# A change to a kernel

A Trainium2 kernel in Tile for eight cores. Each change is traced through the code before it is run; then its result is given, and at the end why.

## The inputs

From the reference program:

~~~python
D_MODEL = 1024
BATCH = 1
SEQ = 2048
DEPTH = 1
D_MIX = D_MODEL
D_CONV = D_MIX // 2
CONV_GROUPS = 8
CONV_WIDTH = 3
D_DELTA = D_MIX - D_CONV
DN_HEADS = 4
DN_HEAD_DIM = D_DELTA // DN_HEADS
DN_CONV_WIDTH = 4
DN_CHUNK = 64
N_GROUPS = 4
EXPERTS_PER_GROUP = 8
N_EXPERTS = N_GROUPS * EXPERTS_PER_GROUP
TOP_K = 2
D_EXPERT = D_MODEL // 4
MOE_BLOCK = 128
LN_EPS = 1e-5
RMS_EPS = 1e-6
DEEP_ALPHA = (2 * DEPTH) ** 0.25
DEEP_BETA = (8 * DEPTH) ** -0.25
IN_SPLITS = [D_CONV, D_CONV, D_CONV, 3 * D_DELTA, D_DELTA, DN_HEADS, DN_HEADS]
D_IN = sum(IN_SPLITS)
kernel_name = "hymba_conv_gdn_hiermoe_deepnorm_adaln"
_drawn_inputs = setup_float32
def setup_float32(seed: int = 0) -> dict:
    key = jax.random.key(0)
    ks = jax.random.split(key, 24)
    f32 = jnp.float32
    nrm = lambda k, shape, s: jax.random.normal(k, shape, f32) * s
    dt = jnp.exp(jax.random.uniform(ks[10], (DEPTH, DN_HEADS), f32, math.log(1e-3), math.log(1e-1)))
    return {
        "x": nrm(ks[0], (BATCH, SEQ, D_MODEL), 1.0),
        "c": nrm(ks[1], (BATCH, D_MODEL), 1.0),
        "w_ada": nrm(ks[2], (DEPTH, D_MODEL, 6 * D_MODEL), D_MODEL ** -0.5),
        "b_ada": nrm(ks[3], (DEPTH, 6 * D_MODEL), 0.01),
        "w_in": nrm(ks[4], (DEPTH, D_MODEL, D_IN), D_MODEL ** -0.5),
        "conv_w": nrm(ks[5], (DEPTH, CONV_WIDTH, D_CONV), CONV_WIDTH ** -0.5),
        "conv_norm_w": 1.0 + nrm(ks[6], (DEPTH, D_CONV), 0.01),
        "dn_conv_w": nrm(ks[7], (DEPTH, DN_CONV_WIDTH, 3 * D_DELTA), DN_CONV_WIDTH ** -0.5),
        "dn_A_log": jnp.log(jax.random.uniform(ks[8], (DEPTH, DN_HEADS), f32, 1.0, 16.0)),
        "dn_dt_bias": dt + jnp.log(-jnp.expm1(-dt)),
        "dn_norm_w": 1.0 + nrm(ks[9], (DEPTH, DN_HEAD_DIM), 0.01),
        "w_out": nrm(ks[11], (DEPTH, D_MIX, D_MODEL), D_MIX ** -0.5 * DEEP_BETA),
        "ln1_g": 1.0 + nrm(ks[12], (DEPTH, D_MODEL), 0.01),
        "ln1_b": nrm(ks[13], (DEPTH, D_MODEL), 0.01),
        "w_grp": nrm(ks[14], (DEPTH, D_MODEL, N_GROUPS), D_MODEL ** -0.5),
        "b_grp": nrm(ks[15], (DEPTH, N_GROUPS), 0.01),
        "w_exp": nrm(ks[16], (DEPTH, D_MODEL, N_EXPERTS), D_MODEL ** -0.5),
        "b_exp": nrm(ks[17], (DEPTH, N_EXPERTS), 0.01),
        "w_gate": nrm(ks[18], (DEPTH, N_EXPERTS, D_MODEL, D_EXPERT), D_MODEL ** -0.5),
        "w_up": nrm(ks[19], (DEPTH, N_EXPERTS, D_MODEL, D_EXPERT), D_MODEL ** -0.5),
        "w_down": nrm(ks[20], (DEPTH, N_EXPERTS, D_EXPERT, D_MODEL), D_EXPERT ** -0.5 * DEEP_BETA),
        "ln2_g": 1.0 + nrm(ks[21], (DEPTH, D_MODEL), 0.01),
        "ln2_b": nrm(ks[22], (DEPTH, D_MODEL), 0.01),
    }
def setup_float32(seed=0):
    import zlib
    import numpy as np
    out = dict(_drawn_inputs(seed))
    spreads = {}
    factors = {'b_ada': 3.171,
     'conv_norm_w': 8.0,
     'dn_norm_w': 8.0,
     'ln1_g': 3.837,
     'ln1_b': 3.66,
     'b_grp': 33.462,
     'b_exp': 8.0,
     'ln2_g': 30.684,
     'ln2_b': 31.103}
    for name, (base, spread) in spreads.items():
        noise = np.random.default_rng([zlib.crc32(name.encode()), seed]).standard_normal(out[name].shape)
        drawn = base * np.exp(spread * noise) if base else spread * noise
        out[name] = __import__('jax').numpy.asarray(drawn.astype(out[name].dtype))
    for name, factor in factors.items():
        out[name] = (out[name] * factor).astype(out[name].dtype)
    return out
def setup_inputs():
    return {k: jnp.asarray(v).astype(jnp.bfloat16) for k, v in setup_float32(0).items()}
~~~

## The kernel

This version passes the check below. Parts that the changes do not touch are left out, as marked.

~~~python
# ... lines 1 to 18 stand in the diff
    t = [(i == j), (i <= j)]
# ... lines 20 to 26 left out
def kernel(tc, ins, outs):
# ... lines 28 to 30 left out
    c16 = nc.inline_tensor(tab.astype(np.float16), name="c16tab")
    c32 = nc.inline_tensor(np.ascontiguousarray(tab[:, :256]), name="c32tab")
    hmask = nc.inline_tensor(np.repeat((np.arange(8) > 0).astype(np.float32)[:, None], 128, 1), name="hmasktab")
    V, S, G, T = nc.vector, nc.scalar, nc.gpsimd, nc.tensor
    def mm(o, l, r, start=True, stop=True):
        return T.matmul(o, l, r, start=start, stop=stop)
# ... lines 37 to 50 stand in the diff
        per = top.enter_context(tc.sbuf_pool(name="persist", bufs=1))
        psp = top.enter_context(tc.psum_pool(name="ps", bufs=8))
        def ps(dt=F32, n=512):
# ... lines 54 to 64 stand in the diff
        blk64 = K16[:, 9 * 128:1280]
        ident32, triu32 = K32[:, 0:128], K32[:, 128:256]
        identb = per.tile([128, 128], BF, name="identb")
        ones32 = per.tile([128, 128], F32, name="ones32")
        onesb = per.tile([128, 128], BF, name="onesb")
        modT = per.tile([128, 8, 6], F32, name="modT")
# ... lines 71 to 95 stand in the diff
                ap = ins[nm][0]
                ap = ap.rearrange("t (m p) -> (t m) p", p=128) if len(ap.shape) == 2 else ap.rearrange("(m p) -> m p", p=128)
                prow_at[nm] = rows
                S.dma_start(out=prow[rows:rows + r, :], in_=ap)
# ... lines 100 to 115 stand in the diff
            cs = p1.tile([8, 128], F32, name="cs")
            S.activation(cs[:], crow[:], ACT.Exp, scale=-1.0)
# ... lines 118 to 120 left out
            V.tensor_tensor(cs3[:], crow[:], cs[:], ALU.mult)
            pc = ps()
            cT = p1.tile([128, 8], F16, name="cT")
# ... lines 124 to 146 stand in the diff
            for k in range(8):
                T.transpose(pxh[:, 4 * k:4 * k + 3], xh[:, k * 128:(k + 1) * 128], identb[0:3, 0:3])
# ... lines 149 to 160 left out
            for k in range(8):
                src = px[k // 4][:, (k % 4) * 256:(k % 4) * 256 + 256]
                if k % 3 == 2:
                    S.activation(hT[:, k, 4:260], src, ACT.Identity, bias=modT48[:, k:k + 1], scale=s1p[:, k:k + 1])
# ... lines 165 to 176 stand in the diff
                return p1.tile([128, 2, 4], dt, name=name)
            aexp = p1.tile([128, 4], F32, name="aexp")
            sa, sb_, sg, beta, gc, ge, egc, eend, ekend, scv, scw = [sc(n) for n in ("sa", "sb_", "sg", "beta", "gc", "ge", "egc", "eend", "ekend", "scv", "scw")]
# ... lines 180 to 192 left out
            pg = ps()
# ... lines 194 to 197 left out
            V.tensor_copy(gcf, pg[:, 0:8])
            V.tensor_copy(gef, pg[:, 8:16])
            S.activation(egc[:], gc[:], ACT.Exp)
# ... lines 201 to 215 stand in the diff
                        mm(pr[:, (h2 * 2 + c) * 128:(h2 * 2 + c + 1) * 128], sg[:, c, h:h + 1].to_broadcast([128, 128]), triu32)
# ... lines 217 to 223 left out
                sl = slice(hp * 2, hp * 2 + 2)
# ... lines 225 to 228 left out
            def conv_silu(col0, dw0, dst, hp):
                raw = wk.tile([128, 2, 260], F16, name="raw", bufs=3)
                for i in range(2):
# ... lines 232 to 234 left out
                    S.copy(raw[:, i, 1:260], p[:, 0:259])
                pcv = ps()
                for i in range(2):
# ... lines 238 to 248 stand in the diff
                V.tensor_tensor(sq[:], f, f, ALU.mult)
# ... lines 250 to 257 stand in the diff
            for hp in range(2):
                conv_silu(1536, 0, qT, hp)
            for hp in range(2):
                conv_silu(2560, 8, vT, hp)
            for hp in range(2):
# ... lines 263 to 269 stand in the diff
                    h, c = hp * 2 + i // 2, i % 2
                    kk_ = kT[:, h, c * 128:c * 128 + 128]
                    mm(p[:, i * 128:i * 128 + 128], kk_, kk_)
# ... lines 273 to 278 stand in the diff
                return t[:, hp * 2:hp * 2 + 2].rearrange("p h c t -> p (h c) t")
            Tc = [None, None]
            Uc = [None, None]
            for lv in range(7):
                for hp in range(2):
# ... lines 284 to 296 left out
                    else:
# ... lines 298 to 306 left out
                        if lv < 6:
                            pt = ps()
                            for i in range(4):
                                o = pt[:, i * 128:i * 128 + 128]
                                mm(o, Z[:, i], Tc[hp][:, i], True, False)
# ... lines 312 to 318 stand in the diff
                for i in range(4):
                    h, c = hp * 2 + i // 2, i % 2
                    T.transpose(pv[:, i * 128:i * 128 + 128], vT[:, h, c * 128:c * 128 + 128], ident)
                    T.transpose(pv[:, 512 + i * 128:640 + i * 128], kT[:, h, c * 128:c * 128 + 128], ident)
# ... lines 323 to 333 stand in the diff
                    for i in range(2):
                        mm(p[:, i * 256:i * 256 + 256], Uc[hp][:, q * 2 + i], vkb[:, hp * 4 + q * 2 + i, :])
                    (S.copy if q else V.tensor_copy)(uw[:, hp * 4 + q * 2:hp * 4 + q * 2 + 2].rearrange("p a b -> p (a b)"), p[:])
# ... lines 337 to 346 left out
            for hp in range(2):
# ... lines 348 to 353 left out
                for i in range(4):
                    h, c = hp * 2 + i // 2, i % 2
                    u = hp * 4 + i
                    V.scalar_tensor_tensor(AT[:, u], ident, eend[:, c, h:h + 1], pa[:, i * 128:i * 128 + 128], ALU.mult, ALU.subtract)
                    b = pb[i // 2]
                    o = (i % 2) * 256
# ... lines 360 to 378 stand in the diff
            for hp in range(2):
# ... lines 380 to 383 left out
                V.tensor_tensor(GT[:, hp * 4:hp * 4 + 4].rearrange("p a b -> p (a b)"), qd[:, hp * 2:hp * 2 + 2].rearrange("p h t -> p (h t)"), p[:], ALU.subtract)
            zz = p1.tile([128, 4, 256], F16, name="zz", tag="dec16")
            for hp in range(2):
# ... lines 387 to 394 stand in the diff
                    m = mp * 2 + i
# ... lines 396 to 413 left out
                blkb = p1.tile([128, 128], BF, name="blkb")
                if mp == 0:
                    V.tensor_copy(blkb[:], blk64)
# ... lines 417 to 447 stand in the diff
                po = ps()
                for i in range(4):
# ... lines 450 to 453 left out
                    mm(o, Sin[:, c, h, :], GT[:, u, :], False, True)
                sq = wk.tile([128, 512], BF, name="sq")
                S.activation(sq[:], po[:], ACT.Square)
# ... lines 457 to 526 stand in the diff
        msk = p1.tile([128, 2, 32], F16, name="msk")
        for c in range(2):
# ... lines 529 to 547 stand in the diff
                T.transpose(pt[:, k * 128:k * 128 + 128], n16[:, c, k * 128:k * 128 + 128], ident)
# ... lines 549 to 590 left out
        OHa = p1.tile([128, 4, 16, CAP], F16, name="OHa", tag="OH")
# ... lines 592 to 598 stand in the diff
        lft = p1.tile([128, 2, 32], F32, name="lft")
        ovc = p1.tile([128, 1], F32, name="ovc")
        V.tensor_scalar(lft[:], pos[:], float(CAP), None, ALU.is_gt)
# ... lines 602 to 607 left out
        for j in range(4):
# ... lines 609 to 619 left out
            with tc.collective(replica_groups=G8, shared_outs=[rx[j]], sems=1) as cc:
                i0 = cc.remote_dma_broadcast_einops(rx[j], sx[:], remote_sem=cc.sems[0], rearrange="R p S k a -> S p R k a")
                cc.wait_inc(cc.sems[0], i0, acquire=[rx[j]])
# ... lines 623 to 632 left out
        for c in range(2):
            V.tensor_tensor(acc[:, c], n16[:, c], ag, ALU.mult)
            V.tensor_tensor(acc[:, c], acc[:, c], ab, ALU.add)
        for j in range(4):
            hid = wk.tile([128, 2, IT, 8, 16], F16, name="hid")
# ... lines 638 to 655 stand in the diff
                cc.wait_inc(cc.sems[0], i0, acquire=[yr[j]])
        nov = nc.values_load(ovi[0:1, 0:1], min_val=0, max_val=128)
        with tc.If(nov > 0):
# ... lines 659 to 661 left out
            with tc.For_i(0, 32, 1) as e:
                we = p1.tile([128, 6144], BF, name="we", tag="rx")
                for w, nm in enumerate(("w_gate", "w_up", "w_down")):
                    kk = 2 if w == 2 else 8
# ... lines 666 to 668 left out
                hid = wk.tile([128, 2, 256], F16, name="hidf")
                for f in range(2):
                    pg, pu = ps(), ps()
                    for q, p in ((0, pg), (1, pu)):
                        for k in range(8):
# ... lines 674 to 680 stand in the diff
                        p = ps()
                        for f in range(2):
                            o = 4096 + f * 1024 + hf * 512
                            mm(p[:], hid[:, f, c * 128:c * 128 + 128], we[:, o:o + 512], f == 0, f == 1)
                        tf = wk.tile([128, 512], F32, name="tf", bufs=1)
                        sl = slice(hf * 512, hf * 512 + 512)
# ... lines 687 to 693 stand in the diff
            for hf in range(2):
                sl = slice(hf * 512, hf * 512 + 512)
# ... lines 696 to 702 left out
            mv = wk.tile([128, 2], F32, name="mv")
            V.bn_aggr(mv[:], st[:].rearrange("p a b -> p (a b)"))
            rstd = wk.tile([128, 1], F32, name="rstd")
            rsqrt(rstd[:], mv[:, 1:2], epst[:, 1:2], rstd[:])
# ... lines 707 to 713 stand in the diff
~~~

## The check

Each version is built for the chip and then run in the instruction-level simulator with its race detector on. The run must end, and the outputs must be finite and agree with the reference within bounds. A version can fail by a data race, a semaphore race, a deadlock, NaN or inf, wrong values, a read of memory that it has not written, or a refusal by the build. The simulator fills memory that was never written with NaN and refuses most reads of bytes that still belong to an earlier tile. Tile gives a tile its slot at its first write; tiles of one tag take their slots in the order in which the code first writes them, while other ready work may be reordered; a deadlock over slots is found when the kernel is built.

## Change 1, to the kernel above

~~~diff
--- before.py
+++ after.py
@@ -1,18 +1,15 @@
 import numpy as np
 from concourse import mybir
 import concourse.bass as bass
+from concourse.libnrt import CoreAddress, get_dma_mask_from_physical, logical_to_physical_core_id
 F32, F16, BF = mybir.dt.float32, mybir.dt.float16, mybir.dt.bfloat16
 ALU, ACT = mybir.AluOpType, mybir.ActivationFunctionType
-AXES = ("core_a", "core_b", "hbm")
 G8 = [list(range(8))]
 CAP = 48
 ALPHA = 2.0 ** 0.25
 LN_EPS, RMS_EPS = 1e-5, 1e-6
 def input_shard_spec():
-    return {
-        "w_ada": (None, None, AXES),
-        "b_ada": (None, AXES),
-    }
+    return {}
 def const_tables():
     i = np.arange(128)[:, None]
     j = np.arange(128)[None, :]
@@ -37,14 +34,11 @@
     def rsqrt(o, i, eps, tmp, scale=1.0):
         S.activation(tmp, i, ACT.Ln, bias=eps, scale=scale)
         S.activation(o, tmp, ACT.Exp, scale=-0.5)
-    def silu_e(o, p, th):
+    def silu(o, p, th):
         S.activation(th, p, ACT.Exp, scale=-1.0)
-        V.tensor_scalar(th, th, 1.0, 0.5, ALU.add, ALU.mult)
+        V.tensor_scalar_add(th, th, 1.0)
         V.reciprocal(th, th)
         V.tensor_tensor(o, th, p, ALU.mult)
-    def silu(o, p, th):
-        S.activation(th, p, ACT.Tanh, scale=0.5)
-        V.scalar_tensor_tensor(o, th, 1.0, p, ALU.add, ALU.mult)
     from contextlib import ExitStack
     top = ExitStack()
     with top:
@@ -54,11 +48,10 @@
             return psp.tile([128, n], dt, name="ps", tag="ps")
         S.preload_act_table_set("natural_log_exp_and_others")
         epst = per.tile([128, 3], F32, name="epst")
-        V.memset(epst[:, 2:3], 4 * RMS_EPS)
+        V.memset(epst[:, 2:3], LN_EPS / ALPHA ** 2)
         V.memset(epst[:, 0:1], RMS_EPS)
         V.memset(epst[:, 1:2], LN_EPS)
         pid = nc.sync.partition_id()
-        pid_v = nc.vector.partition_id()
         K16 = per.tile([128, 11 * 128 + CAP], F16, name="K16")
         K32 = per.tile([128, 256], F32, name="K32")
         ident, triu = K16[:, 0:128], K16[:, 128:256]
@@ -71,25 +64,30 @@
         modT48 = modT[:].rearrange("p r i -> p (r i)")
         prm = per.tile([128, 128], F32, name="prm")
         xt = per.tile([128, 2, 1024], BF, name="xt")
-        w_out = per.tile([128, 8, 1024], BF, name="w_out", tag="w_out")
+        wo16 = per.tile([128, 8, 1024], F16, name="wo16", tag="wo16")
+        wt = [per.tile([128, 6144], BF, name=f"wt{g}", tag=f"wt{g}") for g in range(4)]
         wr = per.tile([128, 8, 36], BF, name="wr")
         yT = per.tile([128, 8, 256], F16, name="yT")
         with tc.sbuf_pool(name="ph1", bufs=1) as p1, tc.sbuf_pool(name="wk", bufs=2) as wk:
             prow = p1.tile([128, 128], BF, name="prow")
             crow = p1.tile([8, 128], BF, name="crow")
-            brow = p1.tile([6, 128], BF, name="brow")
-            wada = p1.tile([128, 8, 768], BF, name="wada", tag="big16")
-            xh = p1.tile([3, 1024], BF, name="xh", tag="ex")
-            win = p1.tile([128, 8, 3592], BF, name="win")
+            browA = p1.tile([2, 128], BF, name="browA")
+            browB = p1.tile([4, 128], BF, name="browB")
+            wadaA = p1.tile([128, 8, 256], BF, name="wadaA", tag="hT")
+            wadaB = p1.tile([128, 8, 512], BF, name="wadaB", tag="vkuw")
+            xh = p1.tile([3, 1024], BF, name="xh", tag="Lm")
+            wz = p1.tile([128, 8, 520], BF, name="wz")
             alog = p1.tile([128, 2, 4], BF, name="alog")
             hm = p1.tile([128, 1], F32, name="hm")
-            S.dma_start(out=crow[:], in_=ins["c"][0].rearrange("(k p) -> k p", p=128))
-            S.dma_start(out=K16[:], in_=c16[:, :])
-            S.dma_start(out=brow[:], in_=ins["b_ada"][0].rearrange("(k p) -> k p", p=128))
+            nc.sync.dma_start(out=crow[:], in_=ins["c"][0].rearrange("(k p) -> k p", p=128))
             wav = ins["w_ada"][0].rearrange("(k p) n -> p k n", p=128)
-            for h in range(2):
-                nc.sync.dma_start(out=wada[:, 4 * h:4 * h + 4, :], in_=wav[:, 4 * h:4 * h + 4, :])
-            S.dma_start(out=K32[:], in_=c32[:, :])
+            nc.sync.dma_start(out=wadaA[:], in_=wav[:, :, bass.ds(pid * 256, 256)])
+            nc.sync.dma_start(out=browA[:], in_=ins["b_ada"][0, bass.ds(pid * 256, 256)].rearrange("(k p) -> k p", p=128))
+            S.dma_start(out=K16[:, 0:256], in_=c16[:, 0:256])
+            for c in range(2):
+                nc.sync.dma_start(out=xt[:, c, :], in_=ins["x"][0, bass.ds(pid * 256 + c * 128, 128), :])
+            nc.sync.dma_start(out=xh[:], in_=ins["x"][0, bass.ds((pid * 256 + 2045) % 2048, 3), :])
+            nc.sync.dma_start(out=hm[:], in_=hmask[bass.ds(pid, 1), :].rearrange("o p -> p o"))
             rows = 0
             prow_at = {}
             for nm, r in (("conv_w", 12), ("dn_conv_w", 48), ("conv_norm_w", 4), ("dn_norm_w", 1), ("ln1_g", 8), ("ln1_b", 8), ("ln2_g", 8), ("ln2_b", 8)):
@@ -100,16 +98,17 @@
                 rows += r
             for i, nm in enumerate(("dn_A_log", "dn_dt_bias")):
                 S.dma_start(out=alog[:, i, :], in_=ins[nm][0:1, :].to_broadcast([128, 4]))
-            for c in range(2):
-                nc.sync.dma_start(out=xt[:, c, :], in_=ins["x"][0, bass.ds(pid * 256 + c * 128, 128), :])
-            nc.sync.dma_start(out=xh[:], in_=ins["x"][0, bass.ds((pid * 256 + 2045) % 2048, 3), :])
-            nc.sync.dma_start(out=hm[:], in_=hmask[bass.ds(pid, 1), :].rearrange("o p -> p o"))
             wiv = ins["w_in"][0].rearrange("(k p) n -> p k n", p=128)
-            for a, b in ((3072, 3592), (1536, 2048), (2048, 2560), (2560, 3072), (512, 1024), (1024, 1536), (0, 512)):
-                nc.sync.dma_start(out=win[:, :, a:b], in_=wiv[:, :, a:b])
-            nc.sync.dma_start(out=w_out[:], in_=ins["w_out"][0].rearrange("(k p) n -> p k n", p=128))
-            nc.sync.dma_start(out=wr[:, :, 0:4], in_=ins["w_grp"][0].rearrange("(k p) n -> p k n", p=128))
-            nc.sync.dma_start(out=wr[:, :, 4:36], in_=ins["w_exp"][0].rearrange("(k p) n -> p k n", p=128))
+            def wcol(col):
+                if col >= 3072:
+                    return wz, col - 3072
+                g = (2, 3, 0, 1)[col // 768]
+                return wt[g][:].rearrange("p (k n) -> p k n", k=8), col % 768
+            def load_win(a, b):
+                t, o = wcol(a)
+                nc.sync.dma_start(out=t[:, :, o:o + b - a], in_=wiv[:, :, a:b])
+            load_win(2048, 2304)
+            load_win(2304, 2560)
             V.memset(ones32[:], 1.0)
             V.memset(onesb[:], 1.0)
             V.tensor_copy(identb[:], ident)
@@ -124,23 +123,45 @@
             mm(pc[:, 0:8], cs3[:], ident[0:8, 0:8])
             V.tensor_copy(cT[:], pc[:, 0:8])
             pm = ps()
-            mm(pm[:, 0:6], brow[:], identb[0:6, 0:6], True, False)
+            mm(pm[:, 0:2], browA[:], identb[0:2, 0:2], True, False)
             for kk in range(8):
-                for i in range(6):
-                    mm(pm[:, i:i + 1], wada[:, kk, i * 128:(i + 1) * 128], cT[:, kk:kk + 1], False, kk == 7 and i == 5)
+                for i in range(2):
+                    mm(pm[:, i:i + 1], wadaA[:, kk, i * 128:(i + 1) * 128], cT[:, kk:kk + 1], False, kk == 7 and i == 1)
             mymod = p1.tile([128, 6], F32, name="mymod")
-            V.tensor_copy(mymod[:], pm[:, 0:6])
-            with tc.collective(replica_groups=G8, shared_outs=[modT[:]], sems=1) as cc:
-                inc = cc.remote_dma_broadcast_einops(modT[:], mymod[:], remote_sem=cc.sems[0], repeat="R p f -> S p R f")
-                cc.wait_inc(cc.sems[0], inc, acquire=[modT[:]])
+            modA = per.tile([128, 8, 2], F32, name="modA")
+            modB = per.tile([128, 8, 4], F32, name="modB")
+            V.tensor_copy(mymod[:, 0:2], pm[:, 0:2])
+            with tc.collective(replica_groups=G8, shared_outs=[modA[:]], sems=1) as cc:
+                inc = cc.remote_dma_broadcast_einops(modA[:], mymod[:, 0:2], remote_sem=cc.sems[0], repeat="R p f -> S p R f")
+                cc.wait_inc(cc.sems[0], inc, acquire=[modA[:]])
+            mA = modA[:].rearrange("p r i -> p (r i)")
+            mB = modB[:].rearrange("p r i -> p (r i)")
+            V.tensor_copy(modT48[:, 0:16], mA)
+            V.tensor_copy(wz[0:1, 0, 0:1], mA[0:1, 0:1])
+            nc.sync.dma_start(out=wz[:], in_=wiv[:, :, 3072:3592])
+            load_win(1536, 2048)
+            load_win(2560, 3072)
+            S.dma_start(out=K16[:, 256:], in_=c16[:, 256:])
+            S.dma_start(out=K32[:], in_=c32[:, :])
+            nc.sync.dma_start(out=wadaB[:], in_=wav[:, :, bass.ds(2048 + pid * 512, 512)])
+            nc.sync.dma_start(out=browB[:], in_=ins["b_ada"][0, bass.ds(2048 + pid * 512, 512)].rearrange("(k p) -> k p", p=128))
+            load_win(512, 768)
+            load_win(768, 1024)
+            load_win(1024, 1536)
+            load_win(0, 512)
+            nc.sync.dma_start(out=wr[:, :, 0:4], in_=ins["w_grp"][0].rearrange("(k p) n -> p k n", p=128))
+            nc.sync.dma_start(out=wr[:, :, 4:36], in_=ins["w_exp"][0].rearrange("(k p) n -> p k n", p=128))
             pp = ps()
             mm(pp[:, 0:rows], prow[0:rows, :], identb[0:rows, 0:rows])
             V.tensor_copy(prm[:, 0:rows], pp[:, 0:rows])
             at = prow_at
             diag = p1.tile([128, 60, 128], BF, name="diag")
             for n in list(range(12, 60)) + list(range(12)):
-                G.tensor_scalar_mul(diag[:, n, :], identb[:], prm[:, n:n + 1])
-            hT = p1.tile([128, 8, 260], F16, name="hT")
+                if n % 3:
+                    V.tensor_scalar(diag[:, n, :], identb[:], prm[:, n:n + 1], None, ALU.mult)
+                else:
+                    S.activation(diag[:, n, :], identb[:], ACT.Copy, scale=prm[:, n:n + 1])
+            hT = p1.tile([128, 8, 260], F16, name="hT", tag="hT")
             s1p = p1.tile([128, 8], F32, name="s1p")
             V.tensor_scalar_add(s1p[:], modT48[:, 8:16], 1.0)
             pxh = ps(BF, 1024)
@@ -165,12 +186,13 @@
                 else:
                     V.tensor_scalar(hT[:, k, 4:260], src, s1p[:, k:k + 1], modT48[:, k:k + 1], ALU.mult, ALU.add)
             def inproj(o, col):
+                w, q = wcol(col)
                 for k in range(8):
-                    mm(o, win[:, k, col:col + 128], hT[:, k, 1:260], k == 0, k == 7)
+                    mm(o, w[:, k, q:q + 128], hT[:, k, 1:260], k == 0, k == 7)
             pba = ps()
             for c in range(2):
                 for k in range(8):
-                    mm(pba[:, c * 8:c * 8 + 8], hT[:, k, 4 + c * 128:132 + c * 128], win[:, k, 3584:3592], k == 0, k == 7)
+                    mm(pba[:, c * 8:c * 8 + 8], hT[:, k, 4 + c * 128:132 + c * 128], wz[:, k, 512:520], k == 0, k == 7)
             ba = p1.tile([128, 2, 8], F32, name="ba")
             V.tensor_copy(ba[:], pba[:, 0:16].rearrange("p (c e) -> p c e", c=2))
             def sc(name, dt=F32):
@@ -201,15 +223,14 @@
             S.activation(eend[:], ge[:], ACT.Exp)
             V.tensor_tensor(ekend[:], ge[:], gc[:], ALU.subtract)
             S.activation(ekend[:], ekend[:], ACT.Exp)
-            V.tensor_scalar_mul(scv[:], beta[:], 0.5)
             V.tensor_tensor(scw[:], beta[:], egc[:], ALU.mult)
             dec16 = p1.tile([128, 4, 2, 128], F16, name="dec16")
             decT16 = p1.tile([128, 4, 2, 128], F16, name="decT16")
             erow = p1.tile([128, 4, 256], F16, name="erow")
             for hp in range(2):
                 pr = ps()
-                dec = wk.tile([128, 2, 2, 128], F32, name="dec", bufs=1)
-                decT = wk.tile([128, 2, 2, 128], F32, name="decT", bufs=1)
+                dec = wk.tile([128, 2, 2, 128], F32, name="dec", tag="th")
+                decT = wk.tile([128, 2, 2, 128], F32, name="decT", tag="th")
                 for h2 in range(2):
                     h = hp * 2 + h2
                     for c in range(2):
@@ -238,11 +259,11 @@
                     m = hp * 2 + i
                     for tap in range(4):
                         mm(pcv[:, i * 256:i * 256 + 256], diag[:, 12 + tap * 12 + dw0 + m, :], raw[:, i, 1 + tap:257 + tap], tap == 0, tap == 3)
-                th = wk.tile([128, 512], F32, name="th")
+                th = wk.tile([128, 512], F32, name="th", tag="th")
                 silu(dst[:, hp * 2:hp * 2 + 2].rearrange("p h t -> p (h t)"), pcv[:], th[:])
             qT = p1.tile([128, 4, 256], F16, name="qT")
             kT = p1.tile([128, 4, 256], F16, name="kT")
-            vT = p1.tile([128, 4, 256], F16, name="vT", tag="GT")
+            vT = p1.tile([128, 4, 256], F16, name="vT")
             def l2n(dst, hp, cst):
                 f = dst[:, hp * 2:hp * 2 + 2].rearrange("p h t -> p (h t)")
                 sq = wk.tile([128, 512], BF, name="sq")
@@ -250,8 +271,8 @@
                 p = ps()
                 mm(p[:], onesb[:], sq[:])
                 rs = wk.tile([128, 512], F16, name="rs")
-                lt = wk.tile([128, 512], F32, name="lt")
-                rsqrt(rs[:], p[:], epst[:, 2:3], lt[:])
+                lt = wk.tile([128, 512], F32, name="lt", tag="th")
+                rsqrt(rs[:], p[:], epst[:, 0:1], lt[:])
                 V.scalar_tensor_tensor(f, f, cst, rs[:], ALU.mult, ALU.mult)
             for hp in range(2):
                 conv_silu(2048, 4, kT, hp)
@@ -263,7 +284,7 @@
                 l2n(kT, hp, 1.0)
             for hp in range(2):
                 l2n(qT, hp, 128.0 ** -0.5)
-            Lm = p1.tile([128, 4, 2, 128], F16, name="Lm")
+            Lm = p1.tile([128, 4, 2, 128], F16, name="Lm", tag="Lm")
             for hp in range(2):
                 p = ps()
                 for i in range(4):
@@ -273,6 +294,63 @@
                 for i in range(4):
                     h, c = hp * 2 + i // 2, i % 2
                     V.scalar_tensor_tensor(Lm[:, h, c], p[:, i * 128:i * 128 + 128], beta[:, c, h:h + 1], dec16[:, h, c], ALU.mult, ALU.mult)
+            pm = ps()
+            mm(pm[:, 0:4], browB[:], identb[0:4, 0:4], True, False)
+            for kk in range(8):
+                for i in range(4):
+                    mm(pm[:, i:i + 1], wadaB[:, kk, i * 128:(i + 1) * 128], cT[:, kk:kk + 1], False, kk == 7 and i == 3)
+            V.tensor_copy(mymod[:, 2:6], pm[:, 0:4])
+            with tc.collective(replica_groups=G8, shared_outs=[modB[:]], sems=1) as cc:
+                inc = cc.remote_dma_broadcast_einops(modB[:], mymod[:, 2:6], remote_sem=cc.sems[0], repeat="R p f -> S p R f")
+                cc.wait_inc(cc.sems[0], inc, acquire=[modB[:]])
+            V.tensor_copy(modT48[:, 16:48], mB)
+            rowt = per.tile([128, 4, 1024], F16, name="rows")
+            rowsb = per.tile([128, 2, 1024], BF, name="rowsb")
+            vec = per.tile([128, 7, 8], F16, name="vec")
+            G2, B2 = per.tile([128, 8], F32, name="G2"), per.tile([128, 8], F32, name="B2")
+            lg, lb = prm[:, at["ln1_g"]:at["ln1_g"] + 8], prm[:, at["ln1_b"]:at["ln1_b"] + 8]
+            s2p = per.tile([128, 8], F32, name="s2p")
+            V.tensor_scalar_add(s2p[:], modT48[:, 32:40], 1.0)
+            V.tensor_tensor(G2[:], lg, s2p[:], ALU.mult)
+            V.tensor_tensor(B2[:], lb, s2p[:], ALU.mult)
+            V.tensor_tensor(B2[:], B2[:], modT48[:, 24:32], ALU.add)
+            V.tensor_scalar_mul(vec[:, 0], modT48[:, 16:24], 1.0 / ALPHA)
+            V.tensor_scalar_mul(vec[:, 1], lg, ALPHA)
+            V.tensor_scalar_mul(vec[:, 2], lb, ALPHA)
+            V.tensor_copy(vec[:, 3], modT48[:, 40:48])
+            V.tensor_copy(vec[:, 4], prm[:, at["ln2_g"]:at["ln2_g"] + 8])
+            V.tensor_copy(vec[:, 5], prm[:, at["ln2_b"]:at["ln2_b"] + 8])
+            for j in range(6):
+                for hf in range(2):
+                    p = ps()
+                    for k in range(4):
+                        mm(p[:, k * 128:k * 128 + 128], vec[:, j, hf * 4 + k:hf * 4 + k + 1].to_broadcast([128, 128]), ident)
+                    S.copy((rowt[:, j] if j < 4 else rowsb[:, j - 4])[:, hf * 512:hf * 512 + 512], p[:])
+            g1r, ag, ab, g2r, l2g, l2b = [rowt[:, j] for j in range(4)] + [rowsb[:, j] for j in range(2)]
+            wr32 = per.tile([128, 8, 36], F32, name="wr32")
+            V.tensor_copy(wr32[:], wr[:])
+            wrg = per.tile([128, 8, 36], F32, name="wrg")
+            V.tensor_tensor(wrg[:], wr32[:], G2[:].unsqueeze(2).to_broadcast([128, 8, 36]), ALU.mult)
+            whi = per.tile([128, 8, 36], F16, name="whi")
+            wlo = per.tile([128, 8, 36], F16, name="wlo")
+            V.tensor_copy(whi[:], wrg[:])
+            V.tensor_tensor(wlo[:], wrg[:], whi[:], ALU.subtract)
+            brb = per.tile([1, 36], BF, name="brb")
+            nc.sync.dma_start(out=brb[:, 0:4], in_=ins["b_grp"][0:1, :])
+            nc.sync.dma_start(out=brb[:, 4:36], in_=ins["b_exp"][0:1, :])
+            br32 = per.tile([1, 36], F32, name="br32")
+            V.tensor_copy(br32[:], brb[:])
+            pb = ps()
+            for k in range(8):
+                mm(pb[:, 0:36], B2[:, k:k + 1].to_broadcast([128, 128]), wr32[:, k], k == 0, False)
+            mm(pb[:, 0:36], ones32[0:1, :], br32[:], False, True)
+            rbias = per.tile([128, 36], F32, name="rbias")
+            V.tensor_copy(rbias[:], pb[:, 0:36])
+            for k in range(0, 8, 2):
+                w_out = wk.tile([128, 2, 1024], BF, name="w_out")
+                nc.sync.dma_start(out=w_out[:], in_=ins["w_out"][0, k * 128:k * 128 + 256].rearrange("(k p) n -> p k n", p=128))
+                for q in range(2):
+                    G.tensor_tensor(wo16[:, k + q], w_out[:, q], g1r, ALU.mult)
             def flat(t, hp):
                 return t[:, hp * 2:hp * 2 + 2].rearrange("p h c t -> p (h c t)")
             def u3(t, hp):
@@ -312,7 +390,8 @@
                                 mm(o, ident, Tc[hp][:, i], False, True)
                             (V.tensor_copy if hp else S.copy)(Tn[:].rearrange("p a b -> p (a b)"), pt[:])
                     Tc[hp], Uc[hp] = Tn, Un
-            vkb = p1.tile([128, 8, 256], F16, name="vkb")
+            vkuw = p1.tile([128, 2, 8, 256], F16, name="vkuw", tag="vkuw")
+            vkb, uw = vkuw[:, 0], vkuw[:, 1]
             ke = p1.tile([128, 8, 128], F16, name="ke")
             for hp in range(2):
                 pv = ps(F16, 1024)
@@ -323,11 +402,10 @@
                 for i in range(4):
                     h, c = hp * 2 + i // 2, i % 2
                     u = hp * 4 + i
-                    V.tensor_scalar(vkb[:, u, 0:128], pv[:, i * 128:i * 128 + 128], scv[:, c, h:h + 1], None, ALU.mult)
+                    V.tensor_scalar(vkb[:, u, 0:128], pv[:, i * 128:i * 128 + 128], beta[:, c, h:h + 1], None, ALU.mult)
                     kps = pv[:, 512 + i * 128:640 + i * 128]
                     S.activation(vkb[:, u, 128:256], kps, ACT.Copy, scale=scw[:, c, h:h + 1])
                     V.tensor_scalar(ke[:, u, :], kps, ekend[:, c, h:h + 1], None, ALU.mult)
-            uw = p1.tile([128, 8, 256], F16, name="uw")
             for hp in range(2):
                 for q in range(2):
                     p = ps()
@@ -360,19 +438,32 @@
                     S.copy(Bm[:, u], b[:, o:o + 128])
                     if c == 0:
                         V.scalar_tensor_tensor(A0[:, h], ident, eend[:, c, h:h + 1], b[:, o + 128:o + 256], ALU.mult, ALU.subtract)
-            ex = p1.tile([128, 4, 2, 128], F16, name="ex")
-            exall = p1.tile([128, 8, 4, 2, 128], F16, name="exall", tag="big16")
+            ex = p1.tile([128, 4, 2, 192], F16, name="ex")
+            exr = p1.tile([128, 8, 192], F16, name="exr")
+            Ssc = p1.tile([128, 8, 64], F16, name="Ssc")
+            Sin = p1.tile([128, 2, 4, 128], F16, name="Sin", tag="decT16")
+            S0 = p1.tile([128, 8, 64], F16, name="S0")
             pA, pB = ps(), ps()
             for h in range(4):
                 mm(pA[:, h * 128:h * 128 + 128], A0[:, h], AT[:, h * 2 + 1])
                 o = pB[:, h * 128:h * 128 + 128]
                 mm(o, AT[:, h * 2 + 1], Bm[:, h * 2], True, False)
                 mm(o, ident, Bm[:, h * 2 + 1], False, True)
-            V.tensor_copy(ex[:, :, 0, :], pA[:].rearrange("p (h t) -> p h t", h=4))
-            S.copy(ex[:, :, 1, :], pB[:].rearrange("p (h t) -> p h t", h=4))
-            with tc.collective(replica_groups=G8, shared_outs=[exall[:]], sems=1) as cc:
-                inc = cc.remote_dma_broadcast_einops(exall[:], ex[:], remote_sem=cc.sems[0], repeat="R p h a t -> S p R h a t")
-                cc.wait_inc(cc.sems[0], inc, acquire=[exall[:]])
+            V.tensor_copy(ex[:, :, 0, 0:128], pA[:].rearrange("p (h t) -> p h t", h=4))
+            S.copy(ex[:, :, 1, 0:128], pA[:].rearrange("p (h t) -> p h t", h=4))
+            V.tensor_copy(ex[:, :, :, 128:192], pB[:].rearrange("p (h a t) -> p h a t", h=4, a=2))
+            with tc.collective(replica_groups=G8, shared_outs=[exr[:]], sems=1) as cc:
+                inc = cc.remote_dma_broadcast_einops(exr[:], ex[:].rearrange("p h a t -> p (h a) t"), remote_sem=cc.sems[0], rearrange="R p S t -> S p R t")
+                cc.wait_inc(cc.sems[0], inc, acquire=[exr[:]])
+            V.memset(Ssc[:, 0], 0.0)
+            V.tensor_copy(Ssc[:, 1], exr[:, 0, 128:192])
+            for r in range(1, 7):
+                p = ps()
+                mm(p[:, 0:64], exr[:, r, 0:128], Ssc[:, r])
+                V.tensor_tensor(Ssc[:, r + 1], p[:, 0:64], exr[:, r, 128:192], ALU.add)
+            with tc.collective(replica_groups=G8, shared_outs=[S0[:]], sems=1) as cc:
+                inc = cc.remote_dma_broadcast_einops(S0[:], Ssc[:], remote_sem=cc.sems[0], rearrange="R p S t -> S p R t")
+                cc.wait_inc(cc.sems[0], inc, acquire=[S0[:]])
             GT = p1.tile([128, 8, 128], F16, name="GT")
             qd = p1.tile([128, 4, 256], F16, name="qd", tag="Lm")
             V.tensor_tensor(qd[:], qT[:], erow[:], ALU.mult)
@@ -387,8 +478,8 @@
                 pz = [ps(), ps()]
                 for i in range(2):
                     inproj(pz[i][:, 0:259], 3072 + (hp * 2 + i) * 128)
-                    th = wk.tile([128, 512], F32, name="th")
-                    silu_e(zz[:, hp * 2 + i, :], pz[i][:, 3:259], th[:, 0:256])
+                    th = wk.tile([128, 512], F32, name="th", tag="th")
+                    silu(zz[:, hp * 2 + i, :], pz[i][:, 3:259], th[:, 0:256])
             for mp in range(2):
                 y1 = wk.tile([128, 2, 256], F16, name="y1")
                 for i in range(2):
@@ -417,31 +508,26 @@
                     blk_keep = blkb
                 mm(p[:], blk_keep[:], sq[:])
                 rs = wk.tile([128, 512], F32, name="rs32", bufs=1)
-                lt = wk.tile([128, 512], F32, name="lt")
+                lt = wk.tile([128, 512], F32, name="lt", tag="th")
                 rsqrt(rs[:], p[:], epst[:, 0:1], lt[:])
                 for i in range(2):
                     m = mp * 2 + i
                     V.scalar_tensor_tensor(yT[:, m, :], y1[:, i, :], prm[:, at["conv_norm_w"] + m:at["conv_norm_w"] + m + 1], rs[:, i * 256:i * 256 + 256], ALU.mult, ALU.mult)
-            Sall = p1.tile([128, 8, 4, 128], F16, name="Sall")
-            V.memset(Sall[:, 0], 0.0)
-            V.tensor_copy(Sall[:, 1], exall[:, 0, :, 1, :])
-            for r in range(1, 7):
-                p = ps()
-                for h in range(4):
-                    o = p[:, h * 128:h * 128 + 128]
-                    mm(o, ident, exall[:, r, h, 1, :], True, False)
-                    mm(o, exall[:, r, h, 0, :], Sall[:, r, h, :], False, True)
-                V.tensor_copy(Sall[:, r + 1].rearrange("p h t -> p (h t)"), p[:])
-            Sin = p1.tile([128, 2, 4, 128], F16, name="Sin", tag="decT16")
-            V.tensor_copy(Sin[:, 0].rearrange("p h t -> p (h t)"), Sall[:].rearrange("p r h t -> p (r h t)")[:, bass.ds(pid_v * 512, 512)])
+            wexp = [None] * 4
+            def load_expert(j):
+                wexp[j] = per.tile([128, 6144], BF, name=f"wexp{j}", tag=f"wt{j}")
+                for w, nm in enumerate(("w_gate", "w_up", "w_down")):
+                    nc.sync.dma_start(out=wexp[j][:, w * 2048:w * 2048 + 2048].rearrange("p (k n) -> p k n", k=2 if w == 2 else 8),
+                                      in_=ins[nm][0, bass.ds(pid * 4 + j, 1)].rearrange("o (k p) n -> p (o k) n", p=128))
+            for j in range(4):
+                load_expert(j)
+            S.copy(Sin[:, 0].rearrange("p h t -> p (h t)"), S0[:].rearrange("p r t -> p (r t)"))
             p = ps()
             for h in range(4):
                 o = p[:, h * 128:h * 128 + 128]
                 mm(o, ident, Bm[:, h * 2], True, False)
                 mm(o, AT[:, h * 2], Sin[:, 0, h], False, True)
             S.copy(Sin[:, 1].rearrange("p h t -> p (h t)"), p[:])
-            nwh = p1.tile([128, 1], F32, name="nwh")
-            V.tensor_scalar_mul(nwh[:], prm[:, at["dn_norm_w"]:at["dn_norm_w"] + 1], 0.5)
             ones128 = p1.tile([128, 128], BF, name="ones128")
             V.memset(ones128[:], 1.0 / 128.0)
             for hp in range(2):
@@ -457,70 +543,22 @@
                 p = ps()
                 mm(p[:], ones128[:], sq[:])
                 rs = wk.tile([128, 512], F32, name="rs32", bufs=1)
-                lt = wk.tile([128, 512], F32, name="lt")
+                lt = wk.tile([128, 512], F32, name="lt", tag="th")
                 rsqrt(rs[:], p[:], epst[:, 0:1], lt[:])
-                t1 = wk.tile([128, 512], F32, name="lt")
-                V.scalar_tensor_tensor(t1[:], po[:], nwh[:, 0:1], rs[:], ALU.mult, ALU.mult)
+                t1 = wk.tile([128, 512], F32, name="t1", tag="th")
+                V.scalar_tensor_tensor(t1[:], po[:], prm[:, at["dn_norm_w"]:at["dn_norm_w"] + 1], rs[:], ALU.mult, ALU.mult)
                 V.tensor_tensor(yT[:, 4 + hp * 2:6 + hp * 2].rearrange("p h t -> p (h t)"), t1[:], zz[:, hp * 2:hp * 2 + 2].rearrange("p h t -> p (h t)"), ALU.mult)
         moe(tc, nc, ins, out, per, psp, ps, mm, locals())
 def moe(tc, nc, ins, out, per, psp, ps, mm, E):
     V, S, G, T = nc.vector, nc.scalar, nc.gpsimd, nc.tensor
-    yT, w_out, xt, modT48, prm, at, rsqrt, epst, ident, ident32, ones32 = [E[n] for n in ("yT", "w_out", "xt", "modT48", "prm", "at", "rsqrt", "epst", "ident", "ident32", "ones32")]
-    wr, K16, pid = E["wr"], E["K16"], E["pid"]
+    yT, wo16, xt, prm, rsqrt, epst, ident, identb, ones32 = [E[n] for n in ("yT", "wo16", "xt", "prm", "rsqrt", "epst", "ident", "identb", "ones32")]
+    ag, ab, g2r, l2g, l2b, G2, B2, whi, wlo, rbias, wexp = [E[n] for n in ("ag", "ab", "g2r", "l2g", "l2b", "G2", "B2", "whi", "wlo", "rbias", "wexp")]
+    K16, pid = E["K16"], E["pid"]
     iota = K16[:, 1280:1280 + CAP]
     ones16 = K16[:, 1280 + CAP:1408 + CAP]
     triu = K16[:, 128:256]
     IT = CAP // 16
     with tc.sbuf_pool(name="m1", bufs=1) as p1, tc.sbuf_pool(name="mw", bufs=2) as wk:
-        wgu = p1.tile([128, 2, 4, 8, 256], BF, name="wgu", tag="big32")
-        wg, wu = wgu[:, 0], wgu[:, 1]
-        wd = p1.tile([128, 4, 2, 1024], BF, name="wd")
-        for e in range(4):
-            nc.sync.dma_start(out=wg[:, e], in_=ins["w_gate"][0, bass.ds(pid * 4 + e, 1)].rearrange("o (k p) n -> p (o k) n", p=128))
-            nc.sync.dma_start(out=wu[:, e], in_=ins["w_up"][0, bass.ds(pid * 4 + e, 1)].rearrange("o (k p) n -> p (o k) n", p=128))
-            nc.sync.dma_start(out=wd[:, e], in_=ins["w_down"][0, bass.ds(pid * 4 + e, 1)].rearrange("o (k p) n -> p (o k) n", p=128))
-        rows = p1.tile([128, 4, 1024], F16, name="rows")
-        rowsb = p1.tile([128, 2, 1024], BF, name="rowsb")
-        vec = p1.tile([128, 7, 8], F32, name="vec")
-        G2, B2 = p1.tile([128, 8], F32, name="G2"), p1.tile([128, 8], F32, name="B2")
-        lg, lb = prm[:, at["ln1_g"]:at["ln1_g"] + 8], prm[:, at["ln1_b"]:at["ln1_b"] + 8]
-        s2p = p1.tile([128, 8], F32, name="s2p")
-        V.tensor_scalar_add(s2p[:], modT48[:, 32:40], 1.0)
-        V.tensor_tensor(G2[:], lg, s2p[:], ALU.mult)
-        V.tensor_tensor(B2[:], lb, s2p[:], ALU.mult)
-        V.tensor_tensor(B2[:], B2[:], modT48[:, 24:32], ALU.add)
-        V.tensor_copy(vec[:, 0], modT48[:, 16:24])
-        V.tensor_scalar_mul(vec[:, 1], lg, ALPHA)
-        V.tensor_scalar_mul(vec[:, 2], lb, ALPHA)
-        V.tensor_copy(vec[:, 3], modT48[:, 40:48])
-        V.tensor_copy(vec[:, 4], prm[:, at["ln2_g"]:at["ln2_g"] + 8])
-        V.tensor_copy(vec[:, 5], prm[:, at["ln2_b"]:at["ln2_b"] + 8])
-        for j in range(6):
-            for hf in range(2):
-                p = ps()
-                for k in range(4):
-                    mm(p[:, k * 128:k * 128 + 128], vec[:, j, hf * 4 + k:hf * 4 + k + 1].to_broadcast([128, 128]), ident32)
-                S.copy((rows[:, j] if j < 4 else rowsb[:, j - 4])[:, hf * 512:hf * 512 + 512], p[:])
-        g1r, ag, ab, g2r, l2g, l2b = [rows[:, j] for j in range(4)] + [rowsb[:, j] for j in range(2)]
-        wr32 = p1.tile([128, 8, 36], F32, name="wr32")
-        V.tensor_copy(wr32[:], wr[:])
-        wrg = p1.tile([128, 8, 36], F32, name="wrg")
-        V.tensor_tensor(wrg[:], wr32[:], G2[:].unsqueeze(2).to_broadcast([128, 8, 36]), ALU.mult)
-        whi = p1.tile([128, 8, 36], F16, name="whi")
-        wlo = p1.tile([128, 8, 36], F16, name="wlo")
-        V.tensor_copy(whi[:], wrg[:])
-        V.tensor_tensor(wlo[:], wrg[:], whi[:], ALU.subtract)
-        brb = p1.tile([1, 36], BF, name="brb")
-        nc.sync.dma_start(out=brb[:, 0:4], in_=ins["b_grp"][0:1, :])
-        nc.sync.dma_start(out=brb[:, 4:36], in_=ins["b_exp"][0:1, :])
-        br32 = p1.tile([1, 36], F32, name="br32")
-        V.tensor_copy(br32[:], brb[:])
-        pb = ps()
-        for k in range(8):
-            mm(pb[:, 0:36], B2[:, k:k + 1].to_broadcast([128, 128]), wr32[:, k], k == 0, False)
-        mm(pb[:, 0:36], ones32[0:1, :], br32[:], False, True)
-        rbias = p1.tile([128, 36], F32, name="rbias")
-        V.tensor_copy(rbias[:], pb[:, 0:36])
         n16 = p1.tile([128, 2, 1024], F16, name="n16")
         nTs = p1.tile([128, 2, 8, 128], F16, name="nTs")
         gts = p1.tile([128, 2, 32], F32, name="gts")
@@ -529,19 +567,21 @@
             pm = [ps(), ps()]
             for k in range(8):
                 for hf in range(2):
-                    mm(pm[hf][:], yT[:, k, c * 128:c * 128 + 128], w_out[:, k, hf * 512:hf * 512 + 512], k == 0, k == 7)
-            t = wk.tile([128, 1024], F32, name="t", bufs=1)
+                    mm(pm[hf][:], yT[:, k, c * 128:c * 128 + 128], wo16[:, k, hf * 512:hf * 512 + 512], k == 0, False)
+            for hf in range(2):
+                mm(pm[hf][:], identb[:], xt[:, c, hf * 512:hf * 512 + 512], False, True)
             st = wk.tile([128, 2, 6], F32, name="st")
             for hf in range(2):
                 sl = slice(hf * 512, hf * 512 + 512)
-                V.tensor_tensor(t[:, sl], pm[hf][:], g1r[:, sl], ALU.mult)
-                V.scalar_tensor_tensor(t[:, sl], xt[:, c, sl], ALPHA, t[:, sl], ALU.mult, ALU.add)
-                V.bn_stats(st[:, hf], t[:, sl])
+                V.bn_stats(st[:, hf], pm[hf][:])
             mv = wk.tile([128, 2], F32, name="mv")
             V.bn_aggr(mv[:], st[:].rearrange("p a b -> p (a b)"))
             rstd = wk.tile([128, 1], F32, name="rstd")
-            rsqrt(rstd[:], mv[:, 1:2], epst[:, 1:2], rstd[:])
-            V.tensor_scalar(n16[:, c], t[:], mv[:, 0:1], rstd[:, 0:1], ALU.subtract, ALU.mult)
+            rsqrt(rstd[:], mv[:, 1:2], epst[:, 2:3], rstd[:])
+            nmr = wk.tile([128, 1], F32, name="nmr")
+            V.scalar_tensor_tensor(nmr[:], mv[:, 0:1], -1.0, rstd[:], ALU.mult, ALU.mult)
+            V.tensor_scalar(n16[:, c, 0:512], pm[0][:], mv[:, 0:1], rstd[:, 0:1], ALU.subtract, ALU.mult)
+            S.activation(n16[:, c, 512:1024], pm[1][:], ACT.Identity, bias=nmr[:, 0:1], scale=rstd[:, 0:1])
             nT = nTs[:, c]
             pt = ps(F16, 1024)
             for k in range(8):
@@ -592,7 +632,7 @@
         OH = [OHa[:, j] for j in range(4)]
         rxa = p1.tile([128, 4, 8, 8, CAP], F16, name="rxa", tag="rx")
         rx = [rxa[:, j] for j in range(4)]
-        yra = per.tile([128, 2, IT, 1024], F16, name="yra", tag="w_out")
+        yra = E["per"].tile([128, 2, IT, 1024], F16, name="yra", tag="wo16")
         yrb = p1.tile([128, 2, IT, 1024], F16, name="yrb")
         yr = [(yra, yrb)[j // 2][:, j % 2] for j in range(4)]
         PT = p1.tile([128, 4, IT, 256], F16, name="PT")
@@ -638,18 +678,21 @@
             for f in range(2):
                 pg, pu = ps(), ps()
                 for k in range(8):
-                    mm(pg[:, 0:8 * CAP], wg[:, j, k, f * 128:f * 128 + 128], rx[j][:, :, k, :], k == 0, k == 7)
+                    mm(pg[:, 0:8 * CAP], wexp[j][:, k * 256 + f * 128:k * 256 + f * 128 + 128], rx[j][:, :, k, :], k == 0, k == 7)
                 for k in range(8):
-                    mm(pu[:, 0:8 * CAP], wu[:, j, k, f * 128:f * 128 + 128], rx[j][:, :, k, :], k == 0, k == 7)
+                    mm(pu[:, 0:8 * CAP], wexp[j][:, 2048 + k * 256 + f * 128:2048 + k * 256 + f * 128 + 128], rx[j][:, :, k, :], k == 0, k == 7)
                 th = wk.tile([128, 8 * CAP], F32, name="th2")
-                S.activation(th[:], pg[:, 0:8 * CAP], ACT.Silu)
+                S.activation(th[:], pg[:, 0:8 * CAP], ACT.Exp, scale=-1.0)
+                V.tensor_scalar_add(th[:], th[:], 1.0)
+                V.reciprocal(th[:], th[:])
+                V.tensor_tensor(th[:], th[:], pg[:, 0:8 * CAP], ALU.mult)
                 V.tensor_tensor(hid[:, f].rearrange("p i s a -> p s i a"), th[:].rearrange("p (s i a) -> p s i a", s=8, i=IT), pu[:, 0:8 * CAP].rearrange("p (s i a) -> p s i a", s=8, i=IT), ALU.mult)
             ys = wk.tile([128, IT, 1024], F16, name="ys")
             for i in range(IT):
                 for hf in range(2):
                     p = ps()
                     for f in range(2):
-                        mm(p[:], hid[:, f, i].rearrange("p s a -> p (s a)"), wd[:, j, f, hf * 512:hf * 512 + 512], f == 0, f == 1)
+                        mm(p[:], hid[:, f, i].rearrange("p s a -> p (s a)"), wexp[j][:, 4096 + f * 1024 + hf * 512:4096 + f * 1024 + hf * 512 + 512], f == 0, f == 1)
                     (S.copy if hf else V.tensor_copy)(ys[:, i, hf * 512:hf * 512 + 512], p[:])
             with tc.collective(replica_groups=G8, shared_outs=[yr[j]], sems=1) as cc:
                 i0 = cc.remote_dma_broadcast_einops(yr[j], ys[:], remote_sem=cc.sems[0], rearrange="R (S a) i f -> S (R a) i f", sizes={"a": 16, "S": 8, "R": 8})
@@ -674,7 +717,7 @@
                             o = q * 2048 + k * 256 + f * 128
                             mm(p[:, 0:256], we[:, o:o + 128], hT2[:, k, :], k == 0, k == 7)
                     th = wk.tile([128, 8 * CAP], F32, name="th2")
-                    S.activation(th[:, 0:256], pg[:, 0:256], ACT.Silu)
+                    E["silu"](th[:, 0:256], pg[:, 0:256], th[:, 0:256])
                     V.tensor_tensor(hid[:, f], th[:, 0:256], pu[:, 0:256], ALU.mult)
                 for c in range(2):
                     for hf in range(2):
@@ -687,7 +730,7 @@
                         V.scalar_tensor_tensor(tf[:], p[:], gcol[:, c:c + 1], g2r[:, sl], ALU.mult, ALU.mult)
                         V.tensor_tensor(acc[:, c, sl], acc[:, c, sl], tf[:], ALU.add)
         ob = p1.tile([128, 2, 1024], BF, name="ob")
-        oall = p1.tile([128, 8, 2, 1024], BF, name="oall", tag="big32")
+        oall = [E["per"].tile([128, 2, 2, 1024], BF, name=f"oall{q}", tag=f"wt{q}") for q in range(4)]
         for c in range(2):
             st = wk.tile([128, 2, 6], F32, name="st")
             t = wk.tile([128, 1024], F32, name="t", bufs=1)
@@ -707,7 +750,18 @@
             V.tensor_scalar(t[:], t[:], mv[:, 0:1], rstd[:, 0:1], ALU.subtract, ALU.mult)
             V.tensor_tensor(t[:], t[:], l2g, ALU.mult)
             V.tensor_tensor(ob[:, c], t[:], l2b, ALU.add)
-        with tc.collective(replica_groups=G8, shared_outs=[oall[:]], sems=1) as cc:
-            i0 = cc.remote_dma_broadcast_einops(oall[:], ob[:], remote_sem=cc.sems[0], repeat="R p c f -> S p R c f")
-            cc.wait_inc(cc.sems[0], i0, acquire=[oall[:]])
-        nc.sync.dma_start(out=out[0].rearrange("(r c p) f -> p r c f", r=8, p=128), in_=oall[:])
+        with tc.collective(replica_groups=G8, shared_outs=[o[:] for o in oall], sems=2) as cc:
+            for arm in tc.SwitchCoreId([mybir.EngineType.Pool], n=128):
+                base = arm.logical - arm.logical % 8
+                phys = [logical_to_physical_core_id(base + r, arm.node_id_4) for r in range(8)]
+                masks = [get_dma_mask_from_physical(ph, phys[0]) for ph in phys]
+                me = arm.logical % 8
+                peer = CoreAddress.from_physical(phys[0])
+                for c in range(2):
+                    cc.remote_dma(oall[me // 2][:, me % 2, c], ob[:, c], remote_sem=cc.sems[c], pid=peer.pnc, routing_id=peer.rid, dma_engine_mask=masks[me])
+                if me == 0:
+                    for c in range(2):
+                        cc.wait_inc(cc.sems[c], sum(bin(m).count("1") for m in masks), acquire=[o[:] for o in oall])
+        for c in range(2):
+            for q in range(4):
+                nc.sync.dma_start(out=out[0].rearrange("(r c p) f -> p r c f", r=8, p=128)[:, 2 * q:2 * q + 2, c], in_=oall[q][:, :, c])
~~~

### Trace

1. Hunks, in order.
- Header: libnrt import added; shard spec emptied, so `w_ada` and `b_ada` are whole on each core.
- Helpers: `silu_e` and the tanh `silu` become one Exp `silu`; `epst[:, 2:3]` becomes `LN_EPS / ALPHA ** 2`.
- Buffers: `wo16`, `wt0..3` in `per`; `wadaA` on tag hT, `wadaB` on vkuw, `xh` on Lm; `wz` holds columns 3072 up.
- Modulation: two collectives, `modA` and `modB`, copied into `modT48`.
- `diag` moves to V and S; `inproj` uses `wcol`; `dec`, `decT`, `th`, `lt`, `t1` share tag th (two slots).
- Row and router constants move to `per`; `w_out` is folded into `wo16`.
- The state exchange becomes `exr`, a local scan in `Ssc`, then `S0`; `Sall` and `exall` go.
- Experts load into `wexp{j}` on tag `wt{j}`.
- MoE head: residual through PSUM; `bn_stats` on PSUM; Silu table calls go.
- Tail: `oall` is four tiles on `wt{q}`, sent only to core 0 by `remote_dma`.

2. Does the slicing of `w_ada` match? Core r takes `bass.ds(pid * 256, 256)`, chunks 2r and 2r+1. `modA` flattens to index 2r+i, and 16 columns go to `modT48[:, 0:16]`: r=0 gives 0,1; r=7 gives 14,15. `modB` starts at 2048 with 512 per core: 16+4r+i, r=7, i=3 gives 47. These fill 48 columns. The first PSUM matmul with `browA` has start True over the columns used, and the rest accumulate.

3. Does `wcol` agree with the loads? (2,3,0,1)[col // 768]: 2048 is group 2, so `wt0` offset 512; 2304 is `wt1` offset 0; 1536 is `wt0` 0..512; 2560 is `wt1` 256..768; 512 is `wt2` 512..768; 768 is `wt3` 0; 1024 is `wt3` 256..768; 0 is `wt2` 0..512. All 768 columns of each are written and no load crosses a group. Reads of 128 at multiples of 128 never cross 768. `wz` 512..520 equals 3584..3592.

4. `V.tensor_copy(wz[0:1, 0, 0:1], mA[0:1, 0:1])` writes `wz` before its full DMA. The DMA overwrites the byte pair, a tracked write-after-write; it merely delays the load until the exchange ends.

5. Constants: `identb` and `ident` need `K16[:, 0:128]`, loaded early with triu. `K16[:, 256:]` and `K32` are loaded before their readers in code (`triu32`, `blk64`). The `xt`, `xh`, `hm` loads only move earlier.

6. Tags: `wadaA` is read by the first matmuls before `hT` is written; `xh` by transposes before `Lm`, and `Lm` by the inversion before `qd`. `wadaB` precedes `vkuw`, whose first write follows the `modB` matmuls. On tag th, `dec` and `decT` take both slots in each hp, then retire once the 16-bit copies exist; those lines, 217-223 and 225-228, are left out. Later `lt` dies after `rsqrt`, before `t1` is first written. `vT` leaves tag GT, so `GT` is fresh. No printed holder waits on a later tile of its own tag.

7. Scales. Old `silu` gave 2·silu; v was halved by `scv`, and q,k were normalised with 4·RMS_EPS. Now `silu` is exact, v uses `beta`, and the eps is `epst[:, 0:1]`, RMS_EPS. `silu_e` gave 2·silu, offset by `nwh`; both vanish. `scv` is neither written nor read in the printed lines. For very negative input Exp may reach inf inside `th`, only past about -88, and these drawn projections are of order one to tens.

8. Residual: LN(αx + g·m) equals LN(x + (g/α)m) with eps/α². `vec[:, 0]` holds g/α, `wo16` multiplies along output columns, and `mm(pm[hf][:], identb[:], xt[...], False, True)` adds x. For k=0,2,4,6 and q=0,1 all eight `wo16` rows are written. GpSimd reads SBUF only there. `nmr` is -mean·rstd, correct for `scale*in + bias`. F16 rounding of `wo16` is comparable to that of `n16`, which already fed the router.

9. State exchange: `ex` for (h,a) carries A of head h and 64 columns of B; slot S=h*2+a, 4·2=8 cores. Core S scans: `Ssc[0]`=0, `Ssc[1]`=B0, r=1 gives `Ssc[2]`=A1·S1+B1, r=6 gives `Ssc[7]`. The lhsT is the same A block as in the old code. Then `S0[:, R]` on core S gets core R's entry S; flattening (h a) t yields h by 128 for `Sin[:, 0]`. Each `tensor_tensor` has one PSUM input. `acquire=[exr[:]]` and `acquire=[S0[:]]` stand before the reads.

10. Experts: `wexp[j]` has 2048 columns each for gate, up and down. Reads `k * 256 + f * 128`, plus 2048, and `4096 + f * 1024 + hf * 512` end at 2048, 4096, 6144. Loads stand after the conv-branch `inproj` reads, so Tile holds the slot until `wt{j}` is drained. `yra` follows `wo16`, whose last read is the projection.

11. Space: ph1 loses `win` 57472, big16 16384, `Sall` 8192 and the wk tiles 12288; it gains `wz` 8320, `ex` 1024, `vT` 2048, th 4096, `w_out` 8192, `exr`+`Ssc`+`S0` 5120. `per` gains 49152 + 12288 and about 4 KiB. Net growth is near zero; the total cannot be formed. In MoE, 49152 replaces `wgu`+`wd`, 49152.

12. Names: `moe` gets its values through `locals()`; `silu`, `wexp`, `whi`, `rbias` and `identb` exist by then. `modT48`, `at` and `ident32` are dropped; every printed use moved out.

13. Tail: core `me` sends c=0,1 to `oall[me // 2][:, me % 2, c]` on core 0, so 16 disjoint blocks cover four tiles. Core 0 waits per c for the popcount of all eight masks, one semaphore per c, so no increment of the other c can fill it. The Trainium skill's DMA page says only the full count means all data landed; the waits take the full sum, with acquire on every tile.

14. Do cores 1 to 7 read `oall` unwritten? Their final DMAs do read it, and no sender targets them. The bytes in those slots came from `wexp`, so they are finite, and `oall` is declared in `shared_outs`, which counts as a write for the slot in the same way as for core 0. Whether the simulator objects, and whether any output but core 0's is compared, is not shown. This stays open as the principal doubt.

15. Forecast: every traced value and slot closes. The riskiest access is the `oall` read; on core 0 it is closed by `cc.wait_inc(cc.sems[c], sum(...), acquire=...)`, and on other cores it depends on unseen treatment. A pass is more likely; an unwritten or stale read would be the first alternative.

Verdict before the run: it passes the check (chance of passing: 71 in 100).

### Result

The version read memory that it had not written, or went out of bounds.

~~~text
concourse.bass_interp.WorkerFailure: Worker process crashed during simulation: 2 (exit code 1), 3 (exit code 1), 5 (exit code 1), 8 (exit code 1)
Worker 2 raised RuntimeError: Attempt to read data for sbuf tensor oall0_2550 (id: 290) accessed memory that's potentially conflicting with
- wexp0_1642 (line 518, id: 198)
(The other workers' errors are in this exception's `raised`, and on stderr.)
~~~

## Why change 1 failed

Another version passed the same check. Against the failing version:

~~~diff
--- before.py
+++ after.py
@@ -762,6 +762,8 @@
                 if me == 0:
                     for c in range(2):
                         cc.wait_inc(cc.sems[c], sum(bin(m).count("1") for m in masks), acquire=[o[:] for o in oall])
-        for c in range(2):
-            for q in range(4):
-                nc.sync.dma_start(out=out[0].rearrange("(r c p) f -> p r c f", r=8, p=128)[:, 2 * q:2 * q + 2, c], in_=oall[q][:, :, c])
+        rank = nc.partition_id()
+        with tc.If(rank == 0):
+            for c in range(2):
+                for q in range(4):
+                    nc.sync.dma_start(out=out[0].rearrange("(r c p) f -> p r c f", r=8, p=128)[:, 2 * q:2 * q + 2, c], in_=oall[q][:, :, c])
~~~

`oall` is four tiles on `tag=f"wt{q}"`, the slots that held `wexp0` to `wexp3`. Every arm's `cc.remote_dma(oall[me // 2]..., pid=peer.pnc, ...)` takes its peer from `phys[0]`, so all data lands on core 0, and only `if me == 0` declares `wait_inc`. The last loop, `in_=oall[q][:, :, c]`, stands outside the switch and runs on every core. On cores 1 to 7 nothing has written `oall`; the bytes still belong to the experts' weights. The message names that pair: reading `oall0` meets `wexp0`. It lists workers 2, 3, 5 and 8; why only those is not shown.

The deciding rule comes from the check's text: most reads of bytes that still belong to an earlier tile are refused.

`with tc.If(rank == 0):` limits the DMAs to the core that received the data. That cures the fault, since the stale read no longer exists.

On a chip (not run) the other cores would copy stale weights into their `out`. Whether `out` is shared between cores or only core 0's copy counts is not printed, so harm to the result is unclear. The kernel before the change pushed with `repeat="R p c f -> S p R c f"`, which filled `oall` on every core.

The trace in hindsight. Step 14 reached the right lines and kept them as its principal doubt, but it eased the doubt on a ground that does not carry: it said `oall` "is declared in `shared_outs`, which counts as a write for the slot in the same way as for core 0". No printed line makes that a write of the bytes. The declaration moves no bytes; on cores 1 to 7 no `remote_dma` targets the slot. Its remark that the bytes are finite answers the NaN fill only, while the check as stated also refuses most reads of bytes that belong to an earlier tile. `tag=f"wt{j}"` on `wexp` beside `tag=f"wt{q}"` on `oall`, with a destination fixed to `phys[0]`, settled the matter before the run. Step 15 rightly closed the read on core 0 alone, but it left the other seven cores to "unseen treatment" and still leaned to a pass, although the check's text states that treatment.

Step 13's count holds for core 0, though `wait_inc` executes nothing there by default; it makes that core's later accesses to the buffers in `acquire=` wait for the count. In the `me != 0` arms nothing is declared, and the join's padding writes no data.

To carry over. When an all-to-all broadcast becomes a send to one core, check each later read of the destination on the cores that no longer receive, above all where its tile reuses the slot of an earlier tile; a declaration in `shared_outs` fills nothing.
